# A change to a kernel

A Trainium2 kernel in Tile. Each change is traced through the code before it is run; then its result is given, and at the end why.

## The reference

~~~python
import jax, jax.numpy as jnp
from jax import lax
import numpy as np
D_MODEL = 2048
BATCH = 1
SEQ = 512
DEPTH = 1
PLE_DIM = 256
CHUNK = 128
SGU_GROUPS = 8
SGU_GROUP_DIM = 128
SGU_WIDTH = SGU_GROUPS * SGU_GROUP_DIM
SB_HEADS = 8
SB_HEAD_DIM = 128
SB_WIDTH = SB_HEADS * SB_HEAD_DIM
Q_BLOCK = 128
FFN_HIDDEN = ((8 * D_MODEL + 3 * 256 - 1) // (3 * 256)) * 256
EPS = 1e-6
IN_COLS = 2 * SGU_WIDTH + 3 * SB_WIDTH + 2 * D_MODEL
kernel_name = "hybrid_sgu_stickbreaking_block"
def rmsnorm(x, g):
    xf = x.astype(jnp.float32)
    y = xf * lax.rsqrt(jnp.mean(xf * xf, axis=-1, keepdims=True) + EPS)
    return (y * g.astype(jnp.float32)).astype(x.dtype)
def chunked_spatial_gating(u, v, w_s, b_s):
    B, S, G, C = v.shape
    tri = jnp.tril(jnp.ones((CHUNK, CHUNK), dtype=w_s.dtype))
    ws = w_s * tri[None]
    vc = v.reshape(B, S // CHUNK, CHUNK, G, C)
    mixed = jnp.einsum('gts,bnsgc->bntgc', ws, vc)
    mixed = mixed + jnp.transpose(b_s)[None, None, :, :, None]
    return u * mixed.reshape(B, S, G, C)
def stick_breaking_attention(q, k, v):
    B, S, H, Dh = q.shape
    nb = S // Q_BLOCK
    scale = Dh ** -0.5
    qf = jnp.transpose(q, (0, 2, 1, 3))
    kf = jnp.transpose(k, (0, 2, 1, 3))
    vf = jnp.transpose(v, (0, 2, 1, 3))
    key_pos = jnp.arange(S, dtype=jnp.int32)
    def one_block(blk):
        start = blk * Q_BLOCK
        qi = lax.dynamic_slice_in_dim(qf, start, Q_BLOCK, axis=2)
        z = jnp.einsum('bhqd,bhkd->bhqk', qi, kf).astype(jnp.float32) * scale
        q_pos = start + jnp.arange(Q_BLOCK, dtype=jnp.int32)
        strict = key_pos[None, :] < q_pos[:, None]
        log_beta = jax.nn.log_sigmoid(z)
        log_1m = jnp.where(strict, jax.nn.log_sigmoid(-z), jnp.zeros_like(z))
        tail = lax.cumsum(log_1m, axis=3, reverse=True) - log_1m
        w = jnp.where(strict, jnp.exp(log_beta + tail), jnp.zeros_like(z))
        return jnp.einsum('bhqk,bhkd->bhqd', w.astype(vf.dtype), vf)
    out = lax.map(one_block, jnp.arange(nb, dtype=jnp.int32))
    out = jnp.transpose(out, (1, 0, 3, 2, 4))
    return out.reshape(B, S, H, Dh)
def setup_inputs(seed: int = 0) -> dict:
    key = jax.random.key(seed)
    ks = jax.random.split(key, 20)
    f = jnp.float32
    def nrm(k, shape, fan_in):
        return jax.random.normal(k, shape, f) * (fan_in ** -0.5)
    def gain(k, shape):
        return 1.0 + 0.05 * jax.random.normal(k, shape, f)
    return {
        "x": jax.random.normal(ks[0], (BATCH, SEQ, D_MODEL), f),
        "p": jax.random.normal(ks[1], (DEPTH, BATCH, SEQ, PLE_DIM), f),
        "attn_norm_g": gain(ks[2], (DEPTH, D_MODEL)),
        "w_in": nrm(ks[3], (DEPTH, D_MODEL, IN_COLS), D_MODEL),
        "sgu_norm_g": gain(ks[4], (DEPTH, SGU_GROUPS, SGU_GROUP_DIM)),
        "w_s": nrm(ks[5], (DEPTH, SGU_GROUPS, CHUNK, CHUNK), CHUNK),
        "b_s": 1.0 + 0.1 * jax.random.normal(ks[6], (DEPTH, SGU_GROUPS, CHUNK), f),
        "q_norm_g": gain(ks[7], (DEPTH, SB_HEAD_DIM)),
        "k_norm_g": gain(ks[8], (DEPTH, SB_HEAD_DIM)),
        "w_up_a": nrm(ks[9], (DEPTH, SGU_WIDTH, D_MODEL), SGU_WIDTH),
        "w_up_b": nrm(ks[10], (DEPTH, SB_WIDTH, D_MODEL), SB_WIDTH),
        "w_o": nrm(ks[11], (DEPTH, D_MODEL, D_MODEL), D_MODEL),
        "ffn_norm_g": gain(ks[12], (DEPTH, D_MODEL)),
        "w_ffn_in": nrm(ks[13], (DEPTH, D_MODEL, 2 * FFN_HIDDEN), D_MODEL),
        "w_ffn_out": nrm(ks[14], (DEPTH, FFN_HIDDEN, D_MODEL), FFN_HIDDEN),
        "ple_norm_g": gain(ks[15], (DEPTH, D_MODEL)),
        "w_ple_gate": nrm(ks[16], (DEPTH, D_MODEL, D_MODEL), D_MODEL),
        "w_ple": nrm(ks[17], (DEPTH, PLE_DIM, D_MODEL), PLE_DIM),
    }
def reference(x, p, attn_norm_g, w_in, sgu_norm_g, w_s, b_s, q_norm_g, k_norm_g,
              w_up_a, w_up_b, w_o, ffn_norm_g, w_ffn_in, w_ffn_out,
              ple_norm_g, w_ple_gate, w_ple):
    B, S, D = x.shape
    c0 = SGU_WIDTH
    c1 = c0 + SGU_WIDTH
    c2 = c1 + SB_WIDTH
    c3 = c2 + SB_WIDTH
    c4 = c3 + SB_WIDTH
    c5 = c4 + D_MODEL
    for i in range(DEPTH):
        h = rmsnorm(x, attn_norm_g[i])
        proj = h @ w_in[i]
        u = proj[..., :c0]
        v_sgu = proj[..., c0:c1]
        q = proj[..., c1:c2]
        k = proj[..., c2:c3]
        v_att = proj[..., c3:c4]
        g_a = proj[..., c4:c5]
        g_b = proj[..., c5:]
        u = jax.nn.gelu(u).reshape(B, S, SGU_GROUPS, SGU_GROUP_DIM)
        v_sgu = rmsnorm(jax.nn.gelu(v_sgu).reshape(B, S, SGU_GROUPS, SGU_GROUP_DIM), sgu_norm_g[i])
        y_a = chunked_spatial_gating(u, v_sgu, w_s[i], b_s[i]).reshape(B, S, SGU_WIDTH)
        q = rmsnorm(q.reshape(B, S, SB_HEADS, SB_HEAD_DIM), q_norm_g[i])
        k = rmsnorm(k.reshape(B, S, SB_HEADS, SB_HEAD_DIM), k_norm_g[i])
        v_att = v_att.reshape(B, S, SB_HEADS, SB_HEAD_DIM)
        y_b = stick_breaking_attention(q, k, v_att).reshape(B, S, SB_WIDTH)
        merged = jax.nn.sigmoid(g_a) * (y_a @ w_up_a[i]) + jax.nn.sigmoid(g_b) * (y_b @ w_up_b[i])
        x = x + merged @ w_o[i]
        h = rmsnorm(x, ffn_norm_g[i])
        hid = h @ w_ffn_in[i]
        gate = hid[..., :FFN_HIDDEN]
        up = hid[..., FFN_HIDDEN:]
        x = x + (jax.nn.silu(gate) * up) @ w_ffn_out[i]
        ple = p[i] @ w_ple[i]
        x = x + jax.nn.sigmoid(rmsnorm(x, ple_norm_g[i]) @ w_ple_gate[i]) * ple
    return x
_drawn_inputs = setup_inputs
def setup_inputs(seed=0):
    import zlib
    import numpy as np
    out = dict(_drawn_inputs(seed))
    spreads = {}
    factors = {'sgu_norm_g': 5.143, 'q_norm_g': 7.316, 'k_norm_g': 7.445, 'ple_norm_g': 22.925}
    for name, (base, spread) in spreads.items():
        noise = np.random.default_rng([zlib.crc32(name.encode()), seed]).standard_normal(out[name].shape)
        drawn = base * np.exp(spread * noise) if base else spread * noise
        out[name] = __import__('jax').numpy.asarray(drawn.astype(out[name].dtype))
    for name, factor in factors.items():
        out[name] = (out[name] * factor).astype(out[name].dtype)
    return out
~~~

## The kernel

This version passes the check below. Parts that the changes do not touch are left out, as marked.

~~~python
import heapq
from collections import deque
from contextlib import ExitStack
import numpy as np
import concourse.bass as bass
import concourse.tile as tile
from concourse import mybir
from concourse.masks import make_identity
from concourse._compat import with_exitstack
F32 = mybir.dt.float32
F32R = mybir.dt.float32r
AF = mybir.ActivationFunctionType
ALU = mybir.AluOpType
AX = mybir.AxisListType
PSUM = bass.MemoryType.PSUM
P = 128
T = 512
NT = T // P
D = 2048
KU = D // (2 * P)
HID = 5632
KH = HID // P
HEADS = 8
# ... lines 24 to 30 stand in the diff
P1, P2, P3, P4, P5, P6, P7 = (1, 0), (2, 2), (6, 3), (0, 6), (3, 4), (5, 5), (4, 1)
@with_exitstack
def hybrid_layer(
    ctx: ExitStack,
    tc: tile.TileContext,
    xT: bass.AP,
# ... lines 37 to 41 left out
    w_up_a: bass.AP,
# ... lines 43 to 49 left out
):
    nc = tc.nc
    consts = ctx.enter_context(tc.tile_pool(name="consts", bufs=1))
# ... lines 53 to 55 left out
    psm = ctx.enter_context(tc.tile_pool(name="psm", bufs=2, space=PSUM))
    psa = ctx.enter_context(tc.tile_pool(name="psa", bufs=1, space=PSUM))
    names = iter(range(1 << 30))
    def nm(s):
        return f"{s}_{next(names)}"
    class Block:
        def __init__(self, arena, start, n):
            self.arena, self.start, self.n = arena, start, n
        def own(self, a=0, b=None):
            return self.arena.tile[:, self.start + a : self.start + (self.n if b is None else b)]
        def f(self, a=0, b=None):
            x = self.own(a, b)
            return x if self.arena.dt == F32 else x.bitcast(F32)
    class Arena:
        def __init__(self, name, n, dt):
            self.tile, self.dt = keep.tile([P, n], dt, name=name), dt
            self.holes = [(0, n)]
        def take(self, n, how="low"):
# ... lines 74 to 81 left out
            at = min(spots)[1]
# ... lines 83 to 87 left out
        def give(self, block):
            holes = sorted(self.holes + [(block.start, block.n)])
            self.holes = holes[:1]
            for s, n in holes[1:]:
                if sum(self.holes[-1]) == s:
                    self.holes[-1] = (self.holes[-1][0], self.holes[-1][1] + n)
                else:
                    self.holes.append((s, n))
    parts, wholes = Arena("parts", PARTS, F32R), Arena("wholes", WHOLES, F32)
    def take(n, how="low"):
        return wholes.take(n, how)
    def give(*blocks):
        for b in blocks:
            b.arena.give(b)
    def fits(sizes):
        before = parts.holes, wholes.holes
        parts.holes, wholes.holes = list(parts.holes), list(wholes.holes)
# ... lines 105 to 112 left out
    def wide():
        return tmp.tile([P, 1024], F32, tag="out", name=nm("out"))
    def small_bank():
        return psa.tile([P, T], F32, tag="small", name=nm("small"))
    banks = iter(range(1 << 30))
    count = iter(range(1 << 30))
    psr = psa.tile([P, T], F32, name="psr")
    r_banks = [psr]
    def bank():
        tag = ("psy", "psp", "psq")[next(banks) % 3]
        return psm.tile([P, T], F32, tag=tag, name=nm(tag))
# ... lines 124 to 127 left out
    def mark(instruction):
        newest[instruction.ins.engine] = instruction.ins.name
    def after(n, fn):
        heapq.heappush(waiting, (clock[0] + n, next(names), fn))
    def traced():
        return nc.cur_bb.bb.instructions
    def tick():
        clock[0] += 1
        last, units = traced()[-1], dict(newest)
        if builds and clock[0] % 2 == 0 and builds[0].ready() and fits(builds[0].sizes):
            builds.popleft().step()
        while waiting and waiting[0][0] <= clock[0]:
# ... lines 140 to 149 left out
    class Staged:
        def __init__(self, steps):
            self.steps, self.result, self.done, self.at = steps, None, False, 0
# ... lines 153 to 158 left out
        def step(self):
# ... lines 160 to 163 left out
        def get(self):
            while not self.done:
                self.advance()
            return self.result
    def beside(steps, first=1):
        def step():
# ... lines 170 to 173 left out
    def finish_waiting():
        while waiting:
            clock[0] = max(clock[0], waiting[0][0])
            heapq.heappop(waiting)[2]()
    def split_into(hi, lo, src):
        return (nc.scalar.activation(hi, src, AF.Copy),
                nc.vector.tensor_tensor(out=lo, in0=src, in1=hi.bitcast(F32), op=ALU.subtract))
    def mm3(ps, sh, sl, mh, ml, start, stop):
        nc.tensor.matmul(ps, sh, mh, start=start, stop=False)
        nc.tensor.matmul(ps, sh, ml, start=False, stop=False)
        return nc.tensor.matmul(ps, sl, mh, start=False, stop=stop)
    slots = deque()
    def weight_tiles(src):
        slot = slots.popleft()
        raw = slot[0].f(0, src.shape[1])
        nc.sync.dma_start(out=raw, in_=src)
        return slot, raw, slot[1], slot[2]
    chain = {}
    def in_turn(*instructions):
        for i in instructions:
            e = i.ins.engine
            if e in chain:
                tc.add_manual_dep(
                    i.ins, chain[e],
                    mybir.DependencyInfo(mybir.DependencyClass.NoSync,
                                         mybir.DependencyReason.DATA),
                    reason="in its place among the weights")
# ... lines 201 to 218 stand in the diff
                in_turn(sub(s[:, :, 0:2], raw[:, :, 0:1].to_broadcast([P, n, 2, P]),
                            raw[:, :, 1:3]),
                        sub(l[:, :, 0:3], raw[:, :, 1:4], h[:, :, 0:3].bitcast(F32)),
                        sub(s[:, :, 2], s[:, :, 0], raw[:, :, 2]))
            def second():
                in_turn(nc.vector.tensor_tensor(out=s[:, :, 3], in0=s[:, :, 2], in1=raw[:, :, 3],
                                                op=ALU.add),
                        nc.scalar.activation(h[:, :, 3:7], s, AF.Copy))
            def low():
                in_turn(sub(l[:, :, 3:7], s, h[:, :, 3:7].bitcast(F32)))
            return high, first, second, low
        def to(self, step):
            while self.step < step:
                self.steps()[self.step]()
# ... lines 233 to 245 stand in the diff
            prepared[0].to(2)
        ws.to(4)
        if len(prepared) > 1:
            prepared[1].to(1)
        if prepared:
            prepared[0].to(3)
        return ws.get()
# ... lines 253 to 278 stand in the diff
            return super().get()
        def plain(self):
            while self.at < 2:
                self.advance()
            return tuple(b.own() for b in self.blocks)
        def free(self):
# ... lines 285 to 295 stand in the diff
            nc.vector.tensor_tensor(out=b[:, 1:6:4], in0=b[:, 1:5:3],
                                    in1=b[:, 3:4].to_broadcast([P, 2, 256]), op=ALU.add)
            nc.vector.tensor_tensor(out=b[:, 6], in0=b[:, 5], in1=b[:, 2], op=ALU.subtract)
            yield
# ... lines 300 to 356 stand in the diff
            nc.scalar.activation(b[:, 0], self.p[:, :256], AF.Copy)
            nc.vector.tensor_tensor(out=b[:, 1], in0=b[:, 0], in1=self.p[:, 256:],
                                    op=ALU.subtract)
            nc.vector.tensor_tensor(out=b[:, 2], in0=b[:, 1], in1=self.q[:, :256], op=ALU.add)
            nc.vector.tensor_tensor(out=b[:, 1:4:2], in0=b[:, 1:3],
# ... lines 362 to 405 stand in the diff
                      wp.tile([P, 2 * 7 * P], F32R, name=f"wlo{i}")))
    ng = gains.shape[1]
    x_raw = []
    def load_x():
        x_raw.append(take(1024))
        nc.sync.dma_start(out=x_raw[-1].f(), in_=xT[len(x_raw) - 1])
    load_x()
    gcol = consts.tile([P, ng], F32, name="gcol")
    nc.sync.dma_start(out=gcol, in_=gains)
    g_attn, g_ffn, g_ple, g_sgu, g_q, g_k = 0, 16, 32, 48, 56, 57
# ... lines 416 to 429 left out
        return tmp.tile([P, 8], F32, tag="ms", name=nm("ms"))[:, :n]
    def spread(cols):
        ps = small_bank()
# ... lines 433 to 438 left out
    class Norm:
        def __init__(self):
            self.acc = take(T)
            self.done = 0
        def add(self, raw):
            sq, acc = wide(), self.acc.f()
            nc.scalar.activation(sq, raw.f(), AF.Square)
            for i in range(2):
                if self.done == 0 and i == 0:
                    continue
                nc.vector.tensor_tensor(out=acc, in0=acc if self.done else sq[:, :T],
                                        in1=sq[:, i * T : (i + 1) * T], op=ALU.add)
            self.done += 1
            if self.done == KU:
                self.chain = Staged(self.steps())
        def steps(self):
# ... lines 455 to 458 left out
            give(self.acc)
            yield
            self.mean = consts.tile([P, NT], F32, name=nm("mean"))
            nc.vector.tensor_scalar(out=self.mean, in0=ps[:, :NT], scalar1=1.0 / D, scalar2=EPS,
                                    op0=ALU.mult, op1=ALU.add)
            self.cols = consts.tile([P, NT], F32, name=nm("cols"))
            nc.gpsimd.tensor_tensor(out=self.cols, in0=self.mean, in1=expo[:, :NT], op=ALU.pow)
            yield
            ps = spread(self.cols)
            yield
            self.block = take(T)
            nc.scalar.activation(self.block.f(), ps, AF.Copy)
# ... lines 471 to 483 stand in the diff
        for k in range(PLE // P):
            raw, hi, lo = take(T), parts.take(T, "high"), parts.take(T, "high")
            nc.sync.dma_start(out=raw.f(), in_=pT[k])
            split_into(hi.own(), lo.own(), raw.f())
            give(raw)
            ps_p.append((hi, lo))
    def ple_pair(j, bank):
        slot, wh, wl = plain_weights(w_ple[j])
        o = wide()
        for i in range(2):
            ps = bank()
            for k in range(2):
                s = slice((2 * i + k) * P, (2 * i + k + 1) * P)
                mm3(ps, wh[:, s], wl[:, s], ps_p[k][0].own(), ps_p[k][1].own(), k == 0, k == 1)
            nc.scalar.activation(o[:, i * T : (i + 1) * T], ps, AF.Copy)
        d = tc.dram_tile([P, 1024], F32, name=nm("ple"))
        nc.sync.dma_start(out=d, in_=o)
        ple_spill[j] = d
        slots.append(slot)
    def ple_done():
        for hi, lo in ps_p:
            give(hi, lo)
        ps_p.clear()
    norm1 = Norm()
    def x_form(k):
        def steps(form):
            while len(x_raw) < min(k + 2, KU):
# ... lines 511 to 517 stand in the diff
            for out, x, y, op in ((b[:, 4], b[:, 1], b[:, 0], ALU.subtract),
                                  (v.f(), b[:, 1], b[:, 3], ALU.add),
                                  (b[:, 5], b[:, 4], b[:, 3], ALU.add),
                                  (b[:, 6], b[:, 5], b[:, 2], ALU.subtract)):
                nc.vector.tensor_tensor(out=out, in0=x, in1=y, op=op)
            split_into(hi.own(0, 1024), lo.own(0, 1024), w.f(0, 1024))
            norm1.add(x_raw[k])
            give(x_raw[k])
            yield
            split_into(hi.own(1024), lo.own(1024), w.f(1024))
            give(w)
            yield
# ... lines 530 to 536 stand in the diff
    gate_spill = {}
    att = {}
    def a_tiles():
        for tag, n in (("l", T), ("later", 3 * P), ("w0", T), ("w1", 3 * P), ("w2", 2 * P), ("w3", P),
                       ("k", 1024), ("v", 1024), ("zs", 1024)):
            att[tag] = take(n)
    def a_tile(tag, n=T, start=0):
        return att[tag].f(start, start + n)
    def column_rms(o):
        norm1.row()
        sq = wide()
        nc.scalar.activation(sq, o, AF.Square)
        ps = small_bank()
# ... lines 550 to 552 left out
        ms = small(8)
# ... lines 554 to 575 left out
        nc.scalar.activation(o, o, AF.Copy, scale=gcol[:, g_k : g_k + 1])
    def flip(o, h):
        ps = small_bank()
# ... lines 579 to 582 left out
    def v_prep(o, v):
        for h in range(2):
            yield 2
            ps = flip(o, h)
            for t in range(NT):
                c = h * T + t * P
                nc.scalar.activation(v[:, c : c + P], ps[:, t * P : (t + 1) * P], AF.Copy,
                                     scale=norm1.cols[:, t : t + 1])
    def attention(rnd, qT, kT, got, v):
# ... lines 592 to 641 left out
        def finish(h):
            y = small_bank()
            for j in range(NT):
                c = h * T + j * P
                nc.tensor.matmul(y[:, j * P :], v[:, c : c + P], state.pop((h, "w", j)),
                                 start=j == 0, stop=j == NT - 1)
            nc.scalar.activation(qT[:, h * T : (h + 1) * T], y, AF.Copy)
            if h == 1:
                nc.sync.dma_start(out=y_spill[rnd], in_=qT)
                give(y_b[rnd])
                y_done["b", rnd] = True
# ... lines 653 to 674 left out
    def sgu_v(rnd, o):
        for h in range(2):
            g = 2 * rnd + h
            ws = a_tile("w2", P, rnd % 2 * P)
# ... lines 679 to 709 left out
    def scaled(o, row):
        b = o.rearrange("p (b t) -> p b t", t=T)
        nc.vector.tensor_tensor(out=b, in0=b, in1=row.unsqueeze(1).to_broadcast([P, 2, T]),
                                op=ALU.mult)
    y_done = {}
# ... lines 715 to 717 left out
    for rnd, n in enumerate((4, 3, 3, 4)):
        order += [("q", rnd), ("k", rnd), ("v", rnd)] + gates[:n]
        gates = gates[n:]
    order += [(c[0], int(c[1])) for c in "s0 s1 u0 s2 u1 s3 u2 u3".split()] + gates
    def made():
        srcs = [w_in[first_unit[w] + i] for w, i in order]
        ple_operands()
# ... lines 725 to 735 stand in the diff
                    for x in xs[k + 1 : k + 3]:
# ... lines 737 to 753 stand in the diff
        if n == 0:
            row1 = norm1.row()
            nc.vector.tensor_scalar(out=eps_cols, in0=norm1.mean, scalar1=EPS, scalar2=None,
                                    op0=ALU.mult)
        if n == 0:
            a_tiles()
        if w == "q":
            y_b[i] = take(1024)
            qT = pr.out(y_b[i].f())
            beside(q_prep(qT))
        elif w == "k":
            kT, got = pr.out(a_tile("k", 1024)), []
# ... lines 766 to 770 left out
        elif w == "s":
            y_a[i] = take(1024)
            o = pr.out(y_a[i].f())
            scaled(o, row1)
            nc.scalar.activation(o, o, AF.Gelu_apprx_tanh)
            beside(sgu_v(i, o))
        elif w == "u":
            o = pr.out()
            scaled(o, row1)
            nc.scalar.activation(o, o, AF.Gelu_apprx_tanh)
            nc.vector.tensor_tensor(out=y_a[i].f(), in0=o, in1=y_a[i].f(), op=ALU.mult)
            y_done["a", i] = True
        else:
            o = pr.out()
            d = tc.dram_tile([P, 1024], F32, name=nm("gsp"))
# ... lines 786 to 861 stand in the diff
        nc.vector.tensor_tensor(out=g, in0=g, in1=row2, op=ALU.mult)
# ... lines 863 to 874 stand in the diff
        st = Staged(hidden(m, o))
        st.step()
# ... lines 877 to 928 stand in the diff
    w = w.reshape(k // 256, 2, P, m // 256, 2, P)
    w = np.stack([w[:, a, :, :, b] for a, b in ((0, 1), (1, 1), (0, 0), (1, 0))], axis=3)
    return np.ascontiguousarray(w.transpose(2, 1, 0, 3, 4)).reshape(m // 256, P, 2 * k)
def _row_tiles(w, cols):
    k, m = w.shape
# ... lines 934 to 936 left out
def _tile_pairs(xT):
    k, t = xT.shape
    return np.ascontiguousarray(
        xT.reshape(k // 256, 2, P, t).transpose(0, 2, 1, 3)).reshape(k // 256, P, 2 * t)
def kernel(x, p, attn_norm_g, w_in, sgu_norm_g, w_s, b_s, q_norm_g, k_norm_g,
# ... lines 942 to 953 left out
    ple = _row_tiles(a["w_ple"][0], P)
    arrays = {
        "xT": _tile_pairs(a["x"][0].T),
# ... lines 957 to 974 left out
    args = [nc.dram_tensor(n, v.shape, mybir.dt.from_np(v.dtype), kind="ExternalInput").ap()
            for n, v in arrays.items()]
    args.append(nc.dram_tensor("outT", (KU, P, 1024), F32, kind="ExternalOutput").ap())
# ... lines 978 to 982 left out
~~~

## The check

Each version is built for the chip and then run in the instruction-level simulator with its race detector on. The run must end, and the outputs must be finite and agree with the reference within bounds. A version can fail by a data race, a semaphore race, a deadlock, NaN or inf, wrong values, a read of memory that it has not written, or a refusal by the build. The simulator fills memory that was never written with NaN and refuses most reads of bytes that still belong to an earlier tile. Tile gives a tile its slot at its first write; tiles of one tag take their slots in the order in which the code first writes them, while other ready work may be reordered; a deadlock over slots is found when the kernel is built.

## Change 1, to the kernel above

~~~diff
--- before.py
+++ after.py
@@ -24,7 +24,9 @@
 GROUPS = 8
 PLE = 256
 EPS = 1e-6
-HALF = KH // 4
+OUT = "SSSSPPPP"
+PASSES = "SSSSPPPP", "SSSSPPP", "SSSSPPP"
+GATE = "SSSSPPPP"
 PLACE = 7 * 256
 PARTS = 16 * PLACE
 WHOLES = 14336
@@ -201,18 +203,30 @@
             chain[e] = i.ins.name
             mark(i)
     class Weights:
-        def __init__(self, src, n):
-            self.n, self.step = n, 0
+        def __init__(self, src, n, kind):
+            self.n, self.kind, self.step = n, kind, 0
             self.slot, self.raw, self.hi, self.lo = weight_tiles(src)
-            self.raw = self.raw.rearrange("p (u b c) -> p u b c", u=n, c=P)
-            self.h, self.l = (t[:, : n * 7 * P].rearrange("p (u b c) -> p u b c", u=n, c=P)
-                              for t in (self.hi, self.lo))
-            sums.rotate(1)
-            self.s = sums[0].f(0, n * 4 * P).rearrange("p (u b c) -> p u b c", u=n, c=P)
+            if kind == "S":
+                sums.rotate(1)
         def steps(self):
-            n, h, l, s, raw = self.n, self.h, self.l, self.s, self.raw
+            n = self.n
+            def blocks(t, c):
+                return t[:, : n * c * P].rearrange("p (u b c) -> p u b c", u=n, c=P)
             def sub(out, a, b):
                 return nc.vector.tensor_tensor(out=out, in0=a, in1=b, op=ALU.subtract)
+            def nothing():
+                pass
+            if self.kind == "P":
+                raw, h, l = (t[:, : n * 4 * P] for t in (self.raw, self.hi, self.lo))
+                def high():
+                    in_turn(nc.scalar.activation(h, raw, AF.Copy))
+                def first():
+                    in_turn(sub(l, raw, h.bitcast(F32)))
+                return high, first, nothing, nothing
+            raw, h, l = blocks(self.raw, 4), blocks(self.hi, 7), blocks(self.lo, 7)
+            if self.step == 1:
+                self.s = blocks(sums[0].f(), 4)
+            s = getattr(self, "s", None)
             def high():
                 in_turn(nc.scalar.activation(h[:, :, 0:3], raw[:, :, 1:4], AF.Copy))
             def first():
@@ -233,13 +247,12 @@
                 self.step += 1
         def get(self):
             self.to(4)
-            return self.slot, [tuple(t[:, u * 7 * P : (u + 1) * 7 * P] for t in (self.hi, self.lo))
-                    for u in range(self.n)]
+            w = (7 if self.kind == "S" else 4) * P
+            return self.slot, [tuple(t[:, u * w : (u + 1) * w] for t in (self.hi, self.lo))
+                               for u in range(self.n)]
     planned, prepared = deque(), deque()
-    sums = deque()
-    def strassen_weights(src, n):
-        if not prepared:
-            return Weights(src, n).get()
+    sums = deque(take(1024, "high") for _ in range(2))
+    def next_weights():
         ws = prepared.popleft()
         ahead(2)
         if prepared:
@@ -253,26 +266,23 @@
     def ahead(n):
         while planned and len(prepared) < n:
             prepared.append(Weights(*planned.popleft()))
-    def plan(srcs):
-        sums.extend(take(1024, "high") for _ in range(2))
-        for src in srcs:
-            for k in range(0, KU, 2):
-                planned.append((src[:, k * 4 * P : (k + 2) * 4 * P], 2))
-        ahead(1)
-        prepared[0].to(3)
-    def plan_done():
-        give(*sums)
-        sums.clear()
+    def doubles(kinds):
+        k = 0
+        while k < len(kinds):
+            n = 2 if kinds[k : k + 2] in ("SS", "PP") else 1
+            yield k, n
+            k += n
+    def plan(src, kinds):
+        for k, n in doubles(kinds):
+            planned.append((src[:, k * 4 * P : (k + n) * 4 * P], n, kinds[k]))
     def plain_weights(src):
-        n = src.shape[1]
-        slot, raw, hi, lo = weight_tiles(src)
-        for i in split_into(hi[:, :n], lo[:, :n], raw):
-            mark(i)
-        return slot, hi[:, :n], lo[:, :n]
+        ws = Weights(src, 1, "P")
+        slot, w = ws.get()
+        return slot, *w[0]
     class Form(Staged):
-        def __init__(self, steps, sizes, ready):
+        def __init__(self, kind, steps, sizes, ready):
             super().__init__(steps(self))
-            self.sizes, self.ready = sizes, ready
+            self.kind, self.sizes, self.ready = kind, sizes, ready
         def get(self):
             if self in builds:
                 builds.remove(self)
@@ -285,11 +295,20 @@
             give(*self.blocks)
     def always():
         return True
-    def strassen_form(put, ready=always):
+    def load(src, n=1024):
+        b = take(n)
+        nc.sync.dma_start(out=b.f(0, 1024), in_=src)
+        return b
+    def gained(dst, src, gi, k):
+        return [nc.scalar.activation(dst[:, i * T : (i + 1) * T], src[:, i * T : (i + 1) * T],
+                                     AF.Copy, scale=gcol[:, gi + 2 * k + i : gi + 2 * k + i + 1])
+                for i in range(2)]
+    def strassen_form(src, ready=always, gain=None, raw=PLACE):
         def steps(form):
+            w = src()
             hi, lo = form.blocks = parts.take(PLACE, "place"), parts.take(PLACE, "place")
-            w = take(PLACE)
-            put(w.f(0, 1024))
+            if gain:
+                gained(w.f(), w.f(), *gain)
             yield
             b = w.f().rearrange("p (b c) -> p b c", c=256)
             nc.vector.tensor_tensor(out=b[:, 4], in0=b[:, 1], in1=b[:, 0], op=ALU.subtract)
@@ -300,57 +319,68 @@
             split_into(hi.own(), lo.own(), w.f())
             give(w)
             return hi.own(), lo.own()
-        return Form(steps, [(parts, PLACE, "place")] * 2 + [(wholes, PLACE, "low")], ready)
-    def plain_form(src, ready=always, how="low", raw=0):
+        return Form("S", steps, [(parts, PLACE, "place")] * 2
+                    + [(wholes, raw, "low")] * bool(raw), ready)
+    def plain_form(src, ready=always, gain=None, raw=1024, how="low"):
         def steps(form):
             w = src()
             hi, lo = form.blocks = parts.take(1024, how), parts.take(1024, how)
-            split_into(hi.own(), lo.own(), w.f())
+            if gain:
+                gained(hi.own(), w.f(), *gain)
+                gi, k = gain
+                for i in range(2):
+                    a, b = i * T, (i + 1) * T
+                    nc.vector.scalar_tensor_tensor(
+                        out=lo.own(a, b), in0=w.f(a, b),
+                        scalar=gcol[:, gi + 2 * k + i : gi + 2 * k + i + 1], in1=hi.f(a, b),
+                        op0=ALU.mult, op1=ALU.subtract)
+            else:
+                split_into(hi.own(), lo.own(), w.f())
             give(w)
             return hi.own(), lo.own()
             yield
-        return Form(steps, [(parts, 1024, how)] * 2 + [(wholes, raw, "low")] * bool(raw), ready)
-    def gained_form(src, gi, k, ready=always):
-        def steps(form):
-            raw = src()
-            hi, lo = form.blocks = parts.take(1024), parts.take(1024)
-            for i in range(2):
-                a, b = i * T, (i + 1) * T
-                g = gcol[:, gi + 2 * k + i : gi + 2 * k + i + 1]
-                nc.scalar.activation(hi.own(a, b), raw.f(a, b), AF.Copy, scale=g)
-                nc.vector.scalar_tensor_tensor(out=lo.own(a, b), in0=raw.f(a, b), scalar=g,
-                                               in1=hi.f(a, b), op0=ALU.mult, op1=ALU.subtract)
-            return hi.own(), lo.own()
-            yield
-        return Form(steps, [(parts, 1024, "low")] * 2, ready)
+        return Form("P", steps, [(parts, 1024, how)] * 2 + [(wholes, raw, "low")] * bool(raw),
+                    ready)
+    def form(kind, *args, **kw):
+        return (strassen_form if kind == "S" else plain_form)(*args, **kw)
     class Pair:
-        def __init__(self, before=None):
-            self.r_start = self.r_stop = 1
-            if before:
-                before.r_stop = self.r_start = 0
-            self.y = psm.tile([P, T], F32, tag="psy", name=nm("psy"))
-            self.p = psm.tile([P, T], F32, tag="psp", name=nm("psp"))
-            self.q = psm.tile([P, T], F32, tag="psq", name=nm("psq"))
-            n = next(count)
-            if len(r_banks) == 2:
-                self.r = r_banks[n % 2][:, :256]
+        def __init__(self, kinds):
+            self.n = {k: kinds.count(k) for k in "SP"}
+            self.left = dict(self.n)
+            if self.n["S"]:
+                self.y, self.p, self.q = (psm.tile([P, T], F32, tag=t, name=nm(t))
+                                          for t in ("psy", "psp", "psq"))
+                n = next(count)
+                if len(r_banks) == 2:
+                    self.r = r_banks[n % 2][:, :256]
+                else:
+                    self.r = psr[:, 256 * (n % 2) : 256 * (n % 2 + 1)]
+                self.z = small_bank() if self.n["P"] else None
             else:
-                self.r = psr[:, 256 * (n % 2) : 256 * (n % 2 + 1)]
-        weights = staticmethod(strassen_weights)
-        def add(self, w, x, start, stop):
+                self.y, self.z = bank(), bank()
+            self.o = None
+        def add(self, kind, w, x):
             (wh, wl), (xh, xl) = w, x
-            for ps, first, last, (w, x) in (
-                (self.p[:, :256], 1, 0, P1), (self.p[:, 256:], 0, 1, P6),
-                (self.q[:, :256], 1, 0, P7), (self.q[:, 256:], 0, 1, P4),
-                (self.y[:, :256], 1, 0, P2), (self.y[:, 256:], 0, 1, P3),
-                (self.r, self.r_start, self.r_stop, P5),
+            start, stop = self.left[kind] == self.n[kind], self.left[kind] == 1
+            self.left[kind] -= 1
+            if kind == "P":
+                for ps, s, bs in ((self.y, start and not self.n["S"], (2, 3)),
+                                  (self.z, start, (0, 1))):
+                    for k, b in enumerate(bs):
+                        ws, ms = slice(b * P, (b + 1) * P), slice(k * T, (k + 1) * T)
+                        mark(mm3(ps, wh[:, ws], wl[:, ws], xh[:, ms], xl[:, ms],
+                                 s and k == 0, stop and k == 1))
+                return
+            y_stop = stop and not self.n["P"]
+            for ps, s, e, (w, x) in (
+                (self.p[:, :256], start, False, P1), (self.p[:, 256:], False, stop, P6),
+                (self.q[:, :256], start, False, P7), (self.q[:, 256:], False, stop, P4),
+                (self.y[:, :256], start, False, P2), (self.y[:, 256:], False, y_stop, P3),
+                (self.r, start, stop, P5),
             ):
                 ws, ms = slice(w * P, (w + 1) * P), slice(x * 256, (x + 1) * 256)
-                mark(mm3(ps, wh[:, ws], wl[:, ws], xh[:, ms], xl[:, ms],
-                         start and bool(first), stop and bool(last)))
-        def out(self, o=None):
-            if o is None:
-                o = wide()
+                mark(mm3(ps, wh[:, ws], wl[:, ws], xh[:, ms], xl[:, ms], s, e))
+        def mix(self, o):
             b = o.rearrange("p (b c) -> p b c", c=256)
             p5 = tmp.tile([P, 256], F32, tag="p5", name=nm("p5"), bufs=1)
             nc.scalar.activation(p5, self.r, AF.Copy)
@@ -362,44 +392,44 @@
                                     in1=p5.unsqueeze(1).to_broadcast([P, 2, 256]), op=ALU.add)
             nc.vector.tensor_tensor(out=b[:, 2], in0=b[:, 2], in1=self.q[:, 256:],
                                     op=ALU.subtract)
-            nc.vector.tensor_tensor(out=o[:, :T], in0=o[:, :T], in1=self.y, op=ALU.add)
+        def early(self):
+            self.o = wide()
+            self.mix(self.o)
+        def out(self, o=None):
+            if not self.n["S"]:
+                o = wide() if o is None else o
+                for i, ps in enumerate((self.y, self.z)):
+                    nc.scalar.activation(o[:, i * T : (i + 1) * T], ps, AF.Copy)
+                return o
+            if not self.n["P"]:
+                o = wide() if o is None else o
+                self.mix(o)
+                return self.rest(o, 1)
+            assert o is None
+            return self.rest(self.o)
+        def rest(self, o, n=2):
+            for i, ps in enumerate((self.y, self.z)[:n]):
+                h = o[:, i * T : (i + 1) * T]
+                nc.vector.tensor_tensor(out=h, in0=h, in1=ps, op=ALU.add)
             return o
-    class PlainPair:
-        def __init__(self):
-            self.ps = [bank(), bank()]
-        @staticmethod
-        def weights(src, n):
-            slot, hi, lo = plain_weights(src)
-            return slot, [(hi[:, u * 4 * P : (u + 1) * 4 * P], lo[:, u * 4 * P : (u + 1) * 4 * P])
-                    for u in range(n)]
-        def add(self, w, x, start, stop, tiles=(0, 1)):
-            (wh, wl), (xh, xl) = w, x
-            for m in tiles:
-                for k in range(2):
-                    b = ((2, 3), (0, 1))[m][k]
-                    ws, ms = slice(b * P, (b + 1) * P), slice(k * T, (k + 1) * T)
-                    mark(mm3(self.ps[m], wh[:, ws], wl[:, ws], xh[:, ms], xl[:, ms],
-                             start and k == 0, stop and k == 1))
-        def out(self, o=None):
-            if o is None:
-                o = wide()
-            for i, ps in enumerate(self.ps):
-                nc.scalar.activation(o[:, i * T : (i + 1) * T], ps, AF.Copy)
-            return o
-    def pairs(kind, srcs, forms, last=False):
-        ps = [kind() for _ in srcs]
-        n = len(forms)
-        for k in range(0, n, 2):
-            width = min(2, n - k)
-            for p, src in zip(ps, srcs):
-                slot, ws = kind.weights(src[:, k * 4 * P : (k + width) * 4 * P], width)
-                for u, w in enumerate(ws):
-                    p.add(w, forms[k + u].get(), k + u == 0, k + u == n - 1)
-                    if last and p is ps[-1]:
-                        forms[k + u].free()
-                    tick()
-                slots.append(slot)
-        return ps
+        def onto(self, h):
+            if self.o is not None:
+                nc.vector.tensor_tensor(out=h, in0=h, in1=self.o, op=ALU.add)
+            return self.rest(h)
+    def pair(forms, last=False):
+        kinds = "".join(f.kind for f in forms)
+        p = Pair(kinds)
+        for k, n in doubles(kinds):
+            slot, ws = next_weights()
+            for f, w in zip(forms[k : k + n], ws):
+                p.add(f.kind, w, f.get())
+                if last:
+                    f.free()
+                tick()
+            slots.append(slot)
+            if "SP" in kinds and kinds[: k + n].count("S") == k + n == p.n["S"]:
+                p.early()
+        return p
     nc.scalar.preload_act_table_set("natural_log_exp_and_others")
     for i in range(3):
         slots.append((take(1024, "high"), wp.tile([P, 2 * 7 * P], F32R, name=f"whi{i}"),
@@ -471,13 +501,6 @@
             return self.block.f()
         def row(self):
             return self.chain.get()
-    def gained(raw, gi, k):
-        def put(dst):
-            for i in range(2):
-                s = slice(i * T, (i + 1) * T)
-                nc.scalar.activation(dst[:, s], raw.f(i * T, (i + 1) * T), AF.Copy,
-                                     scale=gcol[:, gi + 2 * k + i : gi + 2 * k + i + 1])
-        return put
     ple_spill = {}
     ps_p = []
     def ple_operands():
@@ -511,7 +534,7 @@
                 load_x()
             hi, lo = form.blocks = parts.take(PLACE, "place"), parts.take(PLACE, "place")
             w = take(PLACE)
-            gained(x_raw[k], g_attn, k)(w.f(0, 1024))
+            gained(w.f(), x_raw[k].f(), g_attn, k)
             yield
             b = w.f().rearrange("p (b c) -> p b c", c=256)
             v = take(256)
@@ -530,7 +553,7 @@
             split_into(hi.own(256, 512), lo.own(256, 512), v.f())
             give(v)
             return hi.own(), lo.own()
-        return Form(steps, [], always)
+        return Form("S", steps, [], always)
     xs = [x_form(k) for k in range(KU)]
     y_a, y_b = [None] * 4, [None] * 4
     y_spill = [tc.dram_tile([P, 1024], F32, name=nm("y")) for _ in range(4)]
@@ -725,11 +748,11 @@
         for i in range(3):
             ple_pair(i, bank)
         ple_done()
-        ps = [PlainPair() for _ in range(3)]
+        ps = [Pair("P" * KU) for _ in range(3)]
         for k in range(KU):
             for p, src in zip(ps, srcs):
-                slot, (w,) = PlainPair.weights(src[:, k * 4 * P : (k + 1) * 4 * P], 1)
-                p.add(w, xs[k].plain(), k == 0, k == KU - 1)
+                slot, *w = plain_weights(src[:, k * 4 * P : (k + 1) * 4 * P])
+                p.add("P", w, xs[k].plain())
                 slots.append(slot)
                 tick()
                 if p is ps[0]:
@@ -737,17 +760,32 @@
                         x.plain()
             xs[k].get()
             if k == KU - 2:
-                plan(srcs[3:])
+                for src in srcs[3:]:
+                    plan(src, "S" * KU)
+                plan_rest()
+                ahead(1)
+                prepared[0].to(3)
         yield from ps
-        for i, src in enumerate(srcs[3:]):
-            yield pairs(Pair, [src], xs, last=i == len(srcs) - 4)[0]
+        for i in range(3, len(srcs)):
+            yield pair(xs, last=i == len(srcs) - 1)
+    def plan_rest():
+        for j in range(KU):
+            for b in "ba":
+                plan((w_up_a if b == "a" else w_up_b)[j], "PPPP")
+        for j in range(KU):
+            plan(w_o[j], OUT)
+        for m in range(KH):
+            plan(w_ffn_in[m], "S" * KU)
+        at = 0
+        for kinds in PASSES:
+            for j in range(KU):
+                plan(w_ffn_out[j][:, at * 4 * P : (at + len(kinds)) * 4 * P], kinds)
+            at += len(kinds)
+        for j in range(KU):
+            plan(w_gate[j], GATE)
     def y_form(c, i):
-        def load():
-            b = take(1024)
-            nc.sync.dma_start(out=b.f(), in_=y_spill[i])
-            return b
-        return plain_form((lambda: y_a[i]) if c == "a" else load, lambda: len(y_done) == 8,
-                          raw=0 if c == "a" else 1024)
+        return plain_form((lambda: y_a[i]) if c == "a" else lambda: load(y_spill[i]),
+                          lambda: len(y_done) == 8, raw=0 if c == "a" else 1024)
     ys = {(c, i): y_form(c, i) for c in "ba" for i in range(4)}
     builds.extend(ys.values())
     for n, ((w, i), pr) in enumerate(zip(order, made())):
@@ -786,76 +824,62 @@
             nc.sync.dma_start(out=d, in_=o)
             gate_spill[w, i] = d
     finish_waiting()
-    plan_done()
     give(*att.values())
-    part, merged, x1 = {}, {}, {}
-    ms = [plain_form(lambda j=j: merged[j], lambda j=j: j in merged, "high") for j in range(KU)]
+    part, merged = {}, {}
+    ms = [form(k, lambda j=j: merged[j], lambda j=j: j in merged, raw=0, **how)
+          for j, k in enumerate(OUT) for how in [{} if k == "S" else {"how": "high"}]]
     builds.extend(ms)
     for j in range(KU):
         for b in "ba":
-            s = take(1024)
-            nc.sync.dma_start(out=s.f(), in_=gate_spill[b, j])
-            def gate(s=s):
-                scaled(s.f(), row1)
-                nc.scalar.activation(s.f(), s.f(), AF.Sigmoid)
+            s = load(gate_spill[b, j], PLACE if b == "a" and OUT[j] == "S" else 1024)
+            g = s.f(0, 1024)
+            def gate(g=g):
+                scaled(g, row1)
+                nc.scalar.activation(g, g, AF.Sigmoid)
             after(1, gate)
-            pr, = pairs(PlainPair, [(w_up_a if b == "a" else w_up_b)[j]],
-                        [ys[b, i] for i in range(4)], last=j == KU - 1)
-            for i, ps in enumerate(pr.ps):
-                h = s.f(i * T, (i + 1) * T)
+            pr = pair([ys[b, i] for i in range(4)], last=j == KU - 1)
+            for h, ps in ((g[:, :T], pr.y), (g[:, T:], pr.z)):
                 nc.vector.tensor_tensor(out=h, in0=h, in1=ps, op=ALU.mult)
             if b == "b":
                 part[j] = s
             else:
-                nc.vector.tensor_tensor(out=s.f(), in0=s.f(), in1=part[j].f(), op=ALU.add)
+                nc.vector.tensor_tensor(out=g, in0=g, in1=part[j].f(), op=ALU.add)
                 give(part.pop(j))
                 merged[j] = s
     finish_waiting()
     give(norm1.block)
     norm2 = Norm()
-    x1_spill = [tc.dram_tile([P, 1024], F32, name=nm("x1")) for _ in range(KU)]
-    def x1_form(j):
-        def put(dst):
-            gained(x1[j], g_ffn, j)(dst)
-            give(x1[j])
-        return strassen_form(put, lambda: j in x1)
-    fs = [x1_form(j) for j in range(KU)]
-    def residual(j, pr):
-        for i, ps in enumerate(pr.ps):
-            h = raw[j].f(i * T, (i + 1) * T)
-            nc.vector.tensor_tensor(out=h, in0=h, in1=ps, op=ALU.add)
-        x1[j] = raw[j]
-        nc.sync.dma_start(out=x1_spill[j], in_=raw[j].f())
-        norm2.add(x1[j])
-    raw = []
-    def load_raw():
-        raw.append(take(1024))
-        nc.sync.dma_start(out=raw[-1].f(), in_=xT[len(raw) - 1])
-    load_raw()
-    for j in range(KU - 2):
-        load_raw()
+    spill = {(n, j): tc.dram_tile([P, 1024], F32, name=nm(n)) for n in ("x1", "sum", "x2")
+             for j in range(KU)}
+    there = set()
+    def spilled_form(kind, n, j, gain=None):
+        return form(kind, lambda: load(spill[n, j], PLACE if kind == "S" else 1024),
+                    lambda: (n, j) in there, gain)
+    fs = [spilled_form("S", "x1", j, (g_ffn, j)) for j in range(KU)]
+    raw = deque([load(xT[0])])
+    for j in range(KU):
+        if j < KU - 1:
+            raw.append(load(xT[j + 1]))
         if j == 1:
             ple_operands()
             builds.extend(fs)
-        residual(j, pairs(PlainPair, [w_o[j]], ms)[0])
-    load_raw()
-    for j, pr in zip((KU - 2, KU - 1), pairs(PlainPair, [w_o[KU - 2], w_o[KU - 1]], ms, last=True)):
-        ple_pair(j - 3, bank)
-        residual(j, pr)
-    plan([w_ffn_in[m] for m in range(KH)])
+        pr = pair(ms, last=j == KU - 1)
+        if j == KU - 1:
+            ple_pair(3, bank)
+            ple_pair(4, bank)
+        h = raw.popleft()
+        pr.onto(h.f())
+        nc.sync.dma_start(out=spill["x1", j], in_=h.f())
+        there.add(("x1", j))
+        norm2.add(h)
+        give(h)
     for j in range(5, 8):
         ple_pair(j, bank)
     ple_done()
     after(3, norm2.chain.step)
-    spilled = [tc.dram_tile([P, 1024], F32, name=nm("hid")) for _ in range(KH // 2)]
-    here = {}
-    def hidden_unit(u):
-        def load():
-            b = take(1024)
-            nc.sync.dma_start(out=b.f(), in_=spilled[u])
-            return b
-        return plain_form(load, lambda: u in here, raw=1024)
-    hs = [hidden_unit(u) for u in range(KH // 2)]
+    spill.update({("hid", u): tc.dram_tile([P, 1024], F32, name=nm("hid"))
+                  for u in range(KH // 2)})
+    hs = [spilled_form(k, "hid", u) for u, k in enumerate("".join(PASSES))]
     builds.extend(hs)
     def hidden(m, o):
         g = o[:, :T]
@@ -863,12 +887,11 @@
         nc.scalar.activation(g, g, AF.Silu)
         yield
         nc.vector.tensor_tensor(out=g, in0=g, in1=o[:, T:], op=ALU.mult)
-        nc.sync.dma_start(out=spilled[m // 2][:, (m % 2) * T : (m % 2 + 1) * T], in_=g)
+        nc.sync.dma_start(out=spill["hid", m // 2][:, (m % 2) * T : (m % 2 + 1) * T], in_=g)
         if m % 2 == 1:
-            here[m // 2] = True
+            there.add(("hid", m // 2))
     for m in range(KH):
-        pr, = pairs(Pair, [w_ffn_in[m]], fs, last=m == KH - 1)
-        o = pr.out()
+        o = pair(fs, last=m == KH - 1).out()
         if m == 0:
             row2 = norm2.row()
             r_banks.append(small_bank())
@@ -877,52 +900,55 @@
         if m == KH - 1:
             st.get()
     r_banks.pop()
-    plan_done()
-    x2 = []
-    done = {}
-    gs = [gained_form(lambda j=j: x2[j], g_ple, j, lambda j=j: j in done) for j in range(KU)]
-    def add_out(j, pr):
-        for i, ps in enumerate(pr.ps):
-            t = wide()[:, :T]
-            nc.vector.tensor_tensor(out=t, in0=row2, in1=ps, op=ALU.mult)
-            h = x2[j].f(i * T, (i + 1) * T)
-            nc.vector.tensor_tensor(out=h, in0=h, in1=t, op=ALU.add)
-    for c in (0, HALF):
-        units = hs[c : c + HALF]
-        if c:
-            norm3 = Norm()
+    gs = [spilled_form(k, "x2", j, (g_ple, j)) for j, k in enumerate(GATE)]
+    norm3 = Norm()
+    at = 0
+    for c, kinds in enumerate(PASSES):
+        units = hs[at : at + len(kinds)]
+        at += len(kinds)
+        if c == len(PASSES) - 1:
             builds.extend(gs)
         for j in range(KU):
-            if c == 0:
-                x2.append(take(1024))
-                nc.sync.dma_start(out=x2[j].f(), in_=x1_spill[j])
-            pr, = pairs(PlainPair, [w_ffn_out[j][:, c * 4 * P : (c + HALF) * 4 * P]], units,
-                        last=j == KU - 1)
-            add_out(j, pr)
-            if c:
-                done[j] = True
-                norm3.add(x2[j])
+            before = load(spill["sum", j]) if c else None
+            x1 = load(spill["x1", j]) if c == len(PASSES) - 1 else None
+            pr = pair(units, last=j == KU - 1)
+            if before is None:
+                nc.sync.dma_start(out=spill["sum", j], in_=pr.out())
+                continue
+            h = before.f()
+            pr.onto(h)
+            if x1 is None:
+                nc.sync.dma_start(out=spill["sum", j], in_=h)
+            else:
+                scaled(h, row2)
+                nc.vector.tensor_tensor(out=h, in0=h, in1=x1.f(), op=ALU.add)
+                nc.sync.dma_start(out=spill["x2", j], in_=h)
+                there.add(("x2", j))
+                norm3.add(before)
+                give(x1)
+            give(before)
     norm3.chain.step()
     for j in range(KU):
-        e = take(1024)
-        nc.sync.dma_start(out=e.f(), in_=ple_spill[j])
-        def finish(o, a, b, j=j, e=e):
-            nc.scalar.activation(o[:, a:b], o[:, a:b], AF.Sigmoid)
-            nc.vector.tensor_tensor(out=o[:, a:b], in0=o[:, a:b], in1=e.f(a, b), op=ALU.mult)
-            nc.vector.tensor_tensor(out=o[:, a:b], in0=o[:, a:b], in1=x2[j].f(a, b), op=ALU.add)
-            nc.sync.dma_start(out=outT[j][:, a:b], in_=o[:, a:b])
+        e, x2 = load(ple_spill[j]), load(spill["x2", j])
+        o = pair(gs, last=j == KU - 1).out()
+        row3 = norm3.row()
+        def finish(a, b, o=o, e=e, x2=x2, j=j):
+            s = o[:, a:b]
+            n = (b - a) // T
+            v = s.rearrange("p (b t) -> p b t", t=T)
+            nc.vector.tensor_tensor(out=v, in0=v, in1=row3.unsqueeze(1).to_broadcast([P, n, T]),
+                                    op=ALU.mult)
+            nc.scalar.activation(s, s, AF.Sigmoid)
+            nc.vector.tensor_tensor(out=s, in0=s, in1=e.f(a, b), op=ALU.mult)
+            nc.vector.tensor_tensor(out=s, in0=s, in1=x2.f(a, b), op=ALU.add)
+            nc.sync.dma_start(out=outT[j][:, a:b], in_=s)
             if b == 2 * T:
-                give(e, x2[j])
-        pr, = pairs(PlainPair, [w_gate[j]], gs)
-        o = wide()
-        row3 = norm3.row()
-        for i, ps in enumerate(pr.ps):
-            nc.vector.tensor_tensor(out=o[:, i * T : (i + 1) * T], in0=row3, in1=ps, op=ALU.mult)
+                give(e, x2)
         if j < KU - 1:
-            after(2, lambda o=o, finish=finish: finish(o, 0, 2 * T))
+            finish(0, 2 * T)
         else:
-            finish(o, 0, T)
-            finish(o, T, 2 * T)
+            finish(0, T)
+            finish(T, 2 * T)
     finish_waiting()
 def _pairs(w):
     k, m = w.shape
~~~

### Trace

1. The diff, in order.
 - Constants: `OUT`, `PASSES`, `GATE` replace `HALF`.
 - `Weights` gets `kind`. `sums.rotate(1)` stays in `__init__`, but the scratch `self.s` is now bound in `steps()` at `self.step == 1`.
 - `sums` is taken once, early. `next_weights` works from one global plan. `plain_weights` goes through `Weights(src, 1, "P")`.
 - Forms: `load`, `gained`, `strassen_form`, `plain_form`, `form`.
 - `Pair` merges both kinds, with banks y, p, q, r and z (tag "small"). `pair` adds `early`.
 - `made` plans `srcs[3:]` and, through `plan_rest`, all later weights but `w_ple` at `k == KU - 2`.
 - The merge, `w_o`, `w_ffn_out` and gate phases spill to DRAM.

2. Weight slots. Three slots exist. `next_weights` pops one item and `ahead(2)` fills `prepared` to two, so at most three slots are out. `slots.append(slot)` follows each item before the next call. From `ple_pair(3, bank)` on, `ple_pair` runs between pairs with two prepared, so one slot is free for its `popleft`; the three calls in `made` run before anything is prepared. In `made`, `ahead(1)` leaves two for the last plain column. This closes.

3. `plain_weights` shape. `ple_pair` uses slices up to `4 * P`, so its source has 512 columns. `n = 1` gives `h`, `l` of 512 columns, and `w = 4 * P` in `get`. `slot, *w` yields a two-element list, which `(wh, wl), (xh, xl) = w, x` unpacks. This closes.

4. PSUM flags of a mixed pair "SSSSPPPP". Trip 0: `self.y[:, :256]` is started and clears the bits of the bank; `self.y[:, 256:]` has start False and overwrites. The Trainium skill's PSUM page states that `first_mm` clears a whole 2 KiB bank and that a matmul without it overwrites where the bit is clear. Trip 4, the first P: `s = start and not self.n["S"]` is False, so y accumulates over all 512 columns, while z starts with block 0. Trip 7 stops both. `psr` halves: the next pair's start clears the other half's bits but not its data, and the previous r has finished accumulating by then. Banks: 3 tags of 2, plus small and psr, make 8. This closes.

5. z against the norm's small banks. During `w_o` the ticks run form builds and no printed `small_bank` user. In the gate phase z is first written at the fifth add. The norm3 chain starts earlier through `norm3.chain.step()`, but the spacing inside `Staged.step` is left out. The later readers of the norm's bank do not read z, so no cycle appears in the printed lines.

6. The scratch `s`. `first` writes `s[:, :, 0:2]` and `s[:, :, 2]`; `second` writes `s[:, :, 3]` and `h[:, :, 3:7]` from s; `low` computes `sub(l[:, :, 3:7], s, h[:, :, 3:7].bitcast(F32))`. So s must survive from step 1 to step 3 of one object. Before the change each object bound `sums[0]` immediately after its own rotate, so neighbours alternated. Now it binds later. Which buffer does each get?

7. First trips. Let `sums = [a, b]`. `ahead(1)` builds W1 and rotates to `[b, a]`. `prepared[0].to(3)` runs W1's steps 0 to 2; at step 1, W1.s = b. The first `next_weights` pops W1. `prepared` is empty, so `ahead(2)` builds two objects: W2 rotates to `[a, b]`, W3 to `[b, a]`. Then `prepared[0].to(2)` runs W2 steps 0 and 1; at step 1, `self.s = blocks(sums[0].f(), 4)`, so W2.s = b. This is W1's buffer.

8. Does W1 still need it? The next line is `ws.to(4)`, which runs W1's step 3, `low`. W2's `first` comes before it in the code and has overwritten s blocks 0, 1 and 2 with W2's sums and differences. W1's `l` blocks 3, 4 and 5 therefore become W2's s minus W1's h. Block 6 is still W1's, since W2's `second` has not run.

9. Could dependency tracking repair that? Both objects name the same bytes, so the write after the earlier read and the later read are ordered in code order: W2's `first`, then W1's `low`. That makes the result deterministic. It is neither a race nor a read of another tile, since both are views of the one `wholes` tile.

10. Steady all-S middle trip. Second call: pop W2, build W4, rotate to `[a, b]`; W3 binds a while W2 holds b. Third call: build W5, rotate, W4 binds b. One rotate per binding alternates, so these trips are correct.

11. Mixed trips. `doubles("SSSSPPPP")` gives SS, SS, PP, PP: objects S1, S2, P1, P2 repeating. Popping the preceding P2 builds S2, which rotates; S1 binds `sums[0]`, say b. Popping S1 builds P1, which does not rotate; `prepared[0]` is S2 and `to(2)` binds b again. S2's `first` overwrites S1's s, then `ws.to(4)` runs S1's `low`. In every pair of `w_o` and the gate that follows this pattern, the first SS double has wrong `lo` blocks 3 to 5. For "SSSSPPP" the third and fourth items are also P kind, so the same thing happens.

12. Size of the error. `l` should be the rounding remainder of s after conversion to F32R. It becomes a difference of two unrelated weight sums, of the order of the weights themselves. `mm3` multiplies `sl` by `mh`, so this enters at full weight, over two of eight units per pair in `w_o` and in the gate, on several Strassen products. The result stays finite because every operand was written.

13. Remaining places. `load` with `PLACE` fills columns 0 to 1024; `strassen_form` writes blocks 4 to 6 before `split_into` reads them. `there` is filled after the spill DMA is issued, and the form's `load` reads the same DRAM tile name. `scaled(h, row2)` takes 1024 columns in two rows, and `finish` passes `n` 1 or 2 rows. `onto` adds y and z as a single PSUM operand each. The arena total cannot be formed, since `take` and `fits` are partly left out; `sums` and slots hold 5120 of 14336 columns.

14. Weighing. Steps 7, 8 and 11 give an aliasing of the weight scratch that is certain on every schedule and reaches every output through `w_o`. No refusal or cycle was established. The forecast is finite but wrong output.

Verdict before the run: it gives wrong values (chance of passing: 4 in 100).

### Result

The version gave wrong values.

~~~text
output 0 (1, 512, 2048): relative error 7.966e-01 (under 2e-2 is asked for); farthest at (0, 492, 1572): 10.524855613708496 for -0.35071617364883423
~~~

## Trying a fix

Steps 7, 8 and 11 found this: late binding of `sums[0]` gives neighbouring "S" objects one scratch. Wrong `lo` blocks reach output 0 through `mm3`, which fits relative error 7.966e-01 against 2e-2 with no race reported. The rotate has to accompany the binding.

~~~diff
--- before.py
+++ after.py
@@ -207,6 +207,4 @@
             self.n, self.kind, self.step = n, kind, 0
             self.slot, self.raw, self.hi, self.lo = weight_tiles(src)
-            if kind == "S":
-                sums.rotate(1)
         def steps(self):
             n = self.n
@@ -226,4 +224,5 @@
             raw, h, l = blocks(self.raw, 4), blocks(self.hi, 7), blocks(self.lo, 7)
             if self.step == 1:
+                sums.rotate(1)
                 self.s = blocks(sums[0].f(), 4)
             s = getattr(self, "s", None)
~~~

Each "S" object reaches step 1 once, in plan order, so consecutive bindings alternate whatever "P" objects lie between. An object's `low` runs before the second next binding, so two buffers suffice. No space, slot or DMA is added, and the instruction order is unchanged. The remaining risk is a second arithmetic fault hidden behind the large error; the mixed flags, block orders and spills recount correctly, so that risk is small. Chance of passing: 90 in 100.

The patched version passed the check.

The run confirms the cure: with the rotate beside the binding, the outputs come within bounds. The patched version was not run on a chip. Nothing of the change is given up, since `kind`, the global plan and the mixed pairs stay. No printed line shows another place to mend, because the all-"S" start, the end of `w_in` and the mixed pairs bind through the same lines. Neither hunk was tested alone.

## Why change 1 failed

The rule is that no object may write a scratch buffer that another object has still to read. Two buffers suffice here while consecutive bindings alternate, because an object's `low` comes before the second next binding. A rotate beside each binding keeps them alternating.

Before the change, `__init__` rotated `sums` and bound `self.s` in consecutive lines, so no other object's rotate could come between. The change split the two.

A chip would be harmed too (not run): the code itself overwrites the block before its last read.

The trace in hindsight. The trace's forecast was right. Steps 7 and 8 decided it, and step 11 shows the recurrence in mixed pairs. Step 1 says that the merge and gate phases spill to DRAM, but in the printed lines they only load spilled tiles, and the gate writes `outT`; of the four, only `w_o` and `w_ffn_out` spill. Step 8 speaks of sums and differences, but `first` writes only differences into blocks 0 to 2; the one sum, block 3, is written by `second`.

The trace leaves out one more place: at the end of `w_in`, popping the last double but one makes a P object without a rotate, so the last double takes the buffer of the last but one before that one's `low`. Step 12 names `w_o` and the gate, leaving `w_ffn_out` to step 11.

Step 5 rests on the left-out body of `Staged.step`, and the space remark of step 13 on left-out lines of `take` and `fits`. The first result settles that no build refusal, deadlock or race came first, and the pass of the patched version settles that no second fault large enough to fail the check was hidden. Neither confirms the space or bank reasoning on a chip.

To carry over. Where a change parts the rotation of scratch buffers from the choice of one, replay both in code order for the first objects and at each change of kind, and check that no other object writes a buffer before its holder's last read.
